# A change to a kernel

A Trainium2 kernel in raw Bass. Each change is traced through the code before it is run; then its result is given, and at the end why.

## The inputs

From the reference program:

~~~python
D_MODEL = 1024
BATCH = 1
SEQ = 256
DEPTH = 2
N_MEM = 256
D_MIX = D_MODEL
CONV_HEADS = 4
CONV_DIM = D_MIX // 4
CONV_WIDTH = 3
REC_HEADS = 4
REC_DIM = D_MIX // 2
REC_HEAD_DIM = REC_DIM // REC_HEADS
REC_EXPAND = 128
REC_FDIM = REC_HEADS * REC_EXPAND
CHUNK = 64
POOL_DIM = D_MIX - CONV_DIM - REC_DIM
POOL_WINDOWS = (2, 4, 8, 16)
POOL_GROUP = POOL_DIM // len(POOL_WINDOWS)
D_IN = 3 * CONV_DIM + 2 * REC_FDIM + 2 * REC_DIM + POOL_DIM
CA_HEADS = 4
CA_HEAD_DIM = D_MODEL // CA_HEADS
D_FF = 2816
ALPHA = (2.0 * DEPTH) ** 0.25
BETA = (8.0 * DEPTH) ** -0.25
LN_EPS = 1e-5
RMS_EPS = 1e-6
GRID_W = 64
CTX_LEN = 256
N_MIXERS = 2
N_HEADS = 8
N_KV_HEADS = 2
HEAD_DIM = D_MODEL // N_HEADS
KV_REP = N_HEADS // N_KV_HEADS
QKV_DIM = (N_HEADS + 2 * N_KV_HEADS) * HEAD_DIM
Q_BLOCK = 128
WINDOW = 128
ROPE_THETA = 10000.0
NEG_INF = -1e30
N_WINDOW_LAYERS = DEPTH // N_MIXERS
PEER_HEADS = 8
PEER_TOPK = 16
N_KEYS = 128
N_EXPERTS = N_KEYS * N_KEYS
PEER_QDIM = 256
def setup_inputs(seed=0):
    out = dict(first_inputs(seed))
    for name, value in second_inputs(seed + 1).items():
        if name != "x":
            out[name + "_2"] = value
    return out
def setup_inputs(seed=0):
    import zlib
    import numpy as np
    out = dict(_drawn_inputs(seed))
    spreads = {}
    factors = {'rec_norm_g': 8.0,
     'pool_scale': 7.025,
     'norm1_gain_2': 8.0,
     'norm2_gain_2': 4.326,
     'q_norm_gain_2': 8.0,
     'k_norm_gain_2': 8.0,
     'attn_sinks_2': 8.0}
    for name, (base, spread) in spreads.items():
        noise = np.random.default_rng([zlib.crc32(name.encode()), seed]).standard_normal(out[name].shape)
        drawn = base * np.exp(spread * noise) if base else spread * noise
        out[name] = __import__('jax').numpy.asarray(drawn.astype(out[name].dtype))
    for name, factor in factors.items():
        out[name] = (out[name] * factor).astype(out[name].dtype)
    return out
~~~

## The kernel

This version passes the check below. Parts that the changes do not touch are left out, as marked.

~~~python
from contextlib import ExitStack, contextmanager
import numpy as np
import concourse.bass as bass
from concourse import mybir
F32 = mybir.dt.float32
BF16 = mybir.dt.bfloat16
U32 = mybir.dt.uint32
U8 = mybir.dt.uint8
ALU = mybir.AluOpType
ACT = mybir.ActivationFunctionType
AX = mybir.AxisListType.X
P = 128
D = 1024
KT = D // P
T = 256
NB = T // P
L = 2
FT = 2816 // P
# ... lines 19 to 24 left out
CA_SCALE = 256.0 ** -0.5
# ... lines 26 to 29 left out
N_KEYS = 128
N_EXPERTS = N_KEYS * N_KEYS
PEER_H = 8
TOPK = 16
SLOTS = PEER_H * TOPK
# ... lines 35 to 43 left out
GR = 8
FT_STEP = 4
FT_TURNS = (FT - 2) // FT_STEP
# ... lines 47 to 52 stand in the diff
LEVEL_DOTS = 3
LATE_DOTS = SLOTS - FF_SLOTS - EARLY_DOTS - 8 * LEVEL_DOTS
MIX_SUMS = 8, 16, 16
assert sum(MIX_SUMS) + FF_SLOTS == SLOTS
# ... lines 57 to 61 left out
    at, out = 0, {}
# ... lines 63 to 68 left out
    def __init__(self, eng, refills=()):
        self.eng, self.refills, self.loops, self.count = eng, refills, [], {}
    def begin(self, name):
        return 0 if name in self.refills else AHEAD.get(name, 0)
    def now(self, sem, back=0):
        v = self.count.setdefault(sem.name, self.begin(sem.name)) - back
        for reg, per in self.loops:
            if per.get(sem.name):
                v = reg * per[sem.name] + v
        return v
    def skip(self, sem, by):
        self.count[sem.name] = self.count.get(sem.name, self.begin(sem.name)) + by
    def next(self, sem, by=1):
        self.skip(sem, by)
        return self.now(sem)
    def adds(self, sem, by=1):
        self.skip(sem, by)
        return by
# ... lines 87 to 97 left out
def program(nc, a, out):
    with ExitStack() as ctx:
        def sems(names):
            return [ctx.enter_context(nc.semaphore(n)) for n in names.split()]
        (consts_in, window_in, vecs_in, masks_in, x_in, mem_in, ctx_in, subk_in) = sems(
            "consts_in window_in vecs_in masks_in x_in mem_in ctx_in subk_in")
        (chunk_done, gate_done, up_done, down_done) = sems(
            "chunk_done gate_done up_done down_done")
# ... lines 106 to 119 left out
        (c_silu, c_rows_in, c_rows_silu, ada_used, ada_taken, ada_done, mods_done) = sems(
            "c_silu c_rows_in c_rows_silu ada_used ada_taken ada_done mods_done")
        (sq2_done, ms2_done, std2_done, norm2_done, mod2_done) = sems(
            "sq2_done ms2_done std2_done norm2_done mod2_done")
        (qkv_taken, qk_sq_done, qk_ms_done, qk_std_done, rot_done, rot_taken, roped) = sems(
# ... lines 125 to 138 stand in the diff
        def sb(name, cols, dt=F32):
            return ctx.enter_context(nc.sbuf_tensor(name, [P, cols], dt))
        def view(tile, at, *dims):
            n = int(np.prod(dims))
            names = [f"d{i}" for i in range(len(dims))]
            if len(dims) == 1:
                return tile[:, at:at + n]
            return tile[:, at:at + n].rearrange(f"p ({' '.join(names)}) -> p {' '.join(names)}",
                                                **dict(zip(names[1:], dims[1:])))
        x_t = view(sb("x_t", KT * T), 0, KT, T)
        mem_tile = sb("mem_t", KT * T)
        mem_t = view(mem_tile, 0, KT, T)
# ... lines 151 to 158 stand in the diff
        vals = view(vals_tile, 0, 4, GROUPS * P)
        cc, n_consts = columns(CONSTS)
# ... lines 161 to 166 left out
        cur = sb("cur", n_first)
        second = sb("second", n_second)
        subk = view(sb("subk", L * 2 * N_KEYS), 0, L, 2, N_KEYS)
# ... lines 170 to 175 stand in the diff
        wts = sb("wts", SLOTS)
        stage = sb("stage", TURN_SLOTS)
        c_rows = fw[:, 0, 0:2, :]
        ada_unread = fw[:, 1, 0, :]
        ada_cols = view(dots, 0, FIRST_ADA, 2)
        zeros = sb("zeros", 512, BF16)
        iota_b = sb("iota_b", TOPK, BF16)
        eps = sb("eps", 2)
        cond = sb("cond", 2 * KT)
        std = sb("std", T)
        stats = sb("stats", 64)
        lbs = sb("lbs", 32)
        arena = sb("arena", 19044)
# ... lines 189 to 191 left out
        ident, mean_d, rot = const("ident"), const("mean_d"), const("rot")
        cos, sin, restart, iota = const("cos"), const("sin"), const("restart"), const("iota")
        rcount = const("rcount", 2, T)
        def vec(tile, where, name, i=0, n=1):
# ... lines 196 to 218 left out
        silu = view(arena, 17444, 2, T)
        hidden = view(arena, 17956, 2, T)
# ... lines 221 to 233 stand in the diff
        pt = view(arena, 9216, 4, REP * P)
        o_t = view(arena, 11264, HEADS, T)
        pq_t = view(arena, 4096, 16, T)
        cand = view(arena, 8192, PEER_H, TOPK * TOPK)
        top_v = view(arena, 12288, 2 * PEER_H, TOPK)
        top_iu = arena[:, 12544:12800].bitcast(U32).rearrange("p (j k) -> p j k", k=TOPK)
        cand2 = view(arena, 12800, PEER_H, TOPK * TOPK)
# ... lines 241 to 249 stand in the diff
        ps_c = ctx.enter_context(nc.psum_tensor("ps_c", [P, 512], F32))
        ps_d = ctx.enter_context(nc.psum_tensor("ps_d", [P, 512], F32))
        acc_t = view(ps_a, 0, KT, T)
        block = ctx.enter_context(nc.Block())
        @block.sync
        def _(eng):
            sp = Lane(eng, ("chunk_done", "gate_done", "up_done", "down_done"))
# ... lines 257 to 310 left out
            chunk_loads(a["second_w"], LAYER_1 + ADA_CHUNKS + 8, 4)
            eng.wait_ge(chunk_done, sp.now(chunk_done))
# ... lines 313 to 319 stand in the diff
        def _(eng):
            po = Lane(eng, ("row_used",))
            G = nc.gpsimd
            def pause():
                eng.sem_inc(pool_pause, 1)
            def gather(table, where, at=0, n=SLOTS):
# ... lines 326 to 341 left out
            for j in range(FIRST_ADA):
                if j >= GR:
                    eng.wait_ge(ada_used, j - GR + 1)
                eng.dma_start(rows[:, j % GR, :], a["ada_rows"][j]).then_inc(ada_in[j % GR], 16)
            eng.wait_ge(ada_used, FIRST_ADA)
# ... lines 347 to 368 stand in the diff
            mm = nc.tensor.matmul
            def chunk(s):
# ... lines 371 to 380 left out
            def fm_group(c, bank, src, act_ready=None):
# ... lines 382 to 389 left out
            def tm_group(c, bank, src):
                w = [chunk((c + t) % WR) for t in range(2)]
                for b in range(NB):
                    for k in range(KT):
                        ins = mm(bank[:, b * T:(b + 1) * T], src[:, k, b * P:(b + 1) * P],
                                 w[k // 4][:, (k % 4) * T:(k % 4 + 1) * T], start=k == 0, stop=k == KT - 1)
                        if b == NB - 1 and k in (3, 7):
                            ins.then_inc(chunk_done, pe.adds(chunk_done))
# ... lines 398 to 419 left out
            def rms():
                mean_of(sq2, ps_c[:, 0:T], mean_d, sq2_done, 4).then_inc(ms2_done, pe.adds(ms2_done))
# ... lines 422 to 486 left out
            def peer_scores(l):
# ... lines 488 to 490 left out
                for b in range(NB):
                    for g in range(PQ_CHUNKS // WR):
# ... lines 493 to 501 left out
                        for t in range(WR):
# ... lines 503 to 507 left out
                            ins.then_inc(chunk_done, pe.adds(chunk_done))
                    eng.wait_ge(pq_taken, pe.next(pq_taken, 2))
                    if b:
                        eng.wait_ge(tm_taken, pe.next(tm_taken))
                    for j in range(2 * PEER_H):
                        ins = mm(ps_a[:, j * N_KEYS:(j + 1) * N_KEYS], pq_t[:, j, b * P:(b + 1) * P],
# ... lines 514 to 519 stand in the diff
                    for b in range(NB):
                        ins = nc.tensor.transpose(acc_t[:, k, b * P:(b + 1) * P], h_tm[:, b, k * P:(k + 1) * P], ident)
                ins.then_inc(po_tm_done, pe.adds(po_tm_done))
            eng.sem_inc(chunk_done, AHEAD["chunk_done"])
            eng.sem_inc(gate_done, AHEAD["gate_done"])
            eng.sem_inc(up_done, AHEAD["up_done"])
# ... lines 526 to 677 left out
            for l in range(L):
                rms()
                if l == 0:
                    finish()
                    eng.wait_ge(x_final, pe.next(x_final, KT))
                qkv([0, 1, 2, 3, 4], True)
                if l == 1:
                    eng.wait_ge(window_in, 16)
# ... lines 686 to 717 stand in the diff
                        scale=D / P, bias=eps[:, 1:2]).then_inc(qk_std_done, ac.adds(qk_std_done))
                for n, g in enumerate(groups):
                    bank = ps_b[:, (g % 2) * 512:(g % 2 + 1) * 512]
                    gain = second[:, sc_["q_gain" if g < 4 else "k_gain"][0] + l:][:, 0:1]
                    eng.wait_ge(chunk_done, ac.next(chunk_done, 2))
                    act(view(arena, 9216 + 512 * g, 512), bank, ACT.Square).then_inc(qk_sq_done, ac.adds(qk_sq_done))
                    act(view(arena, 4096 + 512 * g, 512), bank, ACT.Copy, scale=gain).then_inc(
                        qkv_taken, ac.adds(qkv_taken))
                    if n:
                        deviation(groups[n - 1])
# ... lines 728 to 734 stand in the diff
                    eng.wait_ge(s_max, ac.next(s_max))
                    if sink:
                        act(stats[:, 16:20], stats[:, 12:16], ACT.Exp).then_inc(sink_exp, ac.adds(sink_exp))
                    for r in range(REP):
                        ins = act(probs[u % 2][:, r, 0:n], ps_a[:, r * 512:r * 512 + n], ACT.Exp, scale=SCALE,
                                  bias=stats[:, 4 + r:5 + r], accum_out=stats[:, 8 + r:9 + r])
# ... lines 741 to 755 left out
            def peer_scores(src, l, who):
                ac.skip(chunk_done, WO_CHUNKS)
                rms(src, l, 1, who, x_added)
                for b in range(NB):
                    for g in range(PQ_CHUNKS // WR):
                        if b and g == 2:
# ... lines 762 to 765 left out
                            ins.then_inc(tm_taken, ac.adds(tm_taken))
                        eng.wait_ge(chunk_done, ac.next(chunk_done, WR))
                        act(pq_t[:, WR * g:WR * (g + 1), b * P:(b + 1) * P],
# ... lines 769 to 783 stand in the diff
                        eng.wait_ge(chunk_done, ac.next(chunk_done, WR))
                        act(ada_row[0:2, half, :], ps_b[0:2, half * 512:(half + 1) * 512], ACT.Copy).then_inc(
                            ada_taken, ac.adds(ada_taken))
            def peer_gelu():
                eng.wait_ge(dots_done, ac.next(dots_done))
                act(wts[:, :], dots[:, :], ACT.Gelu_apprx_tanh).then_inc(gelu_done, ac.adds(gelu_done))
# ... lines 790 to 836 left out
            with ac.loop(L, chunk_done=MIX_CHUNKS, up_done=2 * FT, silu_done=2 * FT, hidden_done=2 * FT,
# ... lines 838 to 888 left out
                for b in range(NB):
                    eng.wait_ge(cmax_done, ac.next(cmax_done))
                    for h in range(CA_H):
                        ins = act(ca_e[b][:, h, :], ps_a[:, b * 1024 + h * T:b * 1024 + (h + 1) * T], ACT.Exp,
                                  scale=CA_SCALE, bias=stats[:, 24 + 4 * b + h:25 + 4 * b + h],
                                  accum_out=stats[:, 32 + 4 * b + h:33 + 4 * b + h])
# ... lines 895 to 910 left out
            for l in range(L):
                if l == 0:
                    eng.wait_ge(h_done, ac.now(h_done))
# ... lines 914 to 931 stand in the diff
            V = nc.vector
            def bcast(ap, *shape):
                return ap.to_broadcast([P, *shape])
# ... lines 935 to 958 left out
            def rms(src):
                eng.wait_ge(std2_done, ve.next(std2_done))
                V.reciprocal(std[:, :], std[:, :]).then_inc(dve_step, ve.adds(dve_step))
                eng.wait_ge(dve_step, ve.now(dve_step))
                for j in range(4):
                    V.tensor_tensor(h2[:, 2 * j:2 * j + 2, :], src[:, 2 * j:2 * j + 2, :],
                                                         bcast(std[:, :].unsqueeze(1), 2, T), ALU.mult).then_inc(
                                                             norm2_done, ve.adds(norm2_done))
# ... lines 967 to 1024 left out
            def gated_add(x, ps, l, part, who, added, ready=None):
                for k in range(KT):
                    if ready is not None and k % 2 == 0:
                        eng.wait_ge(ready, ve.next(ready, 2))
                    V.scalar_tensor_tensor(x[:, k, :], ps[:, k, :], mods[:, l, 24 * part + 16 + k, who:who + 1],
                                           x[:, k, :], ALU.mult, ALU.add).then_inc(added, ve.adds(added))
            def best_step(step, values, left, top, at):
                if step == 2:
                    return V.match_replace(left, top[:, 0:8], values, LOWEST)
                src, best = (values, slice(0, 8)) if step < 2 else (left, slice(8, 16))
                if step in (0, 3):
# ... lines 1036 to 1074 stand in the diff
                elif part == 1:
                    for c in range(2):
                        V.tensor_tensor(flat[c], bcast(place[c][:, s0:s1].unsqueeze(2), s1 - s0, TOPK),
                                        bcast(iota_b[:, :].unsqueeze(1), s1 - s0, TOPK),
                                        ALU.is_equal).then_inc(dve_step, ve.adds(dve_step))
                elif part == 2:
                    for c in range(2):
                        V.tensor_tensor(matches[c], matches[c], bcast(ids[:, h0:h1, c, :].unsqueeze(2), n, TOPK, TOPK),
                                        ALU.mult).then_inc(dve_step, ve.adds(dve_step))
# ... lines 1084 to 1089 stand in the diff
                    eng.wait_ge(dve_step, ve.now(dve_step))
                    V.tensor_tensor(sel[3][:, s0:s1], sel[2][:, s0:s1], sel[1][:, s0:s1], ALU.add).then_inc(
# ... lines 1092 to 1122 stand in the diff
                eng.wait_ge(row_used, ve.now(row_used, 1))
                V.scalar_tensor_tensor(acc[s % 2], rows[:, s, :], 1.0, h, ALU.mult, ALU.mult,
                                       accum_out=out).then_inc(row_used, ve.adds(row_used))
# ... lines 1126 to 1133 left out
            def some_slots(summing, h, at, n, acc):
                for q in range(at, at + n):
                    if summing:
                        sum_slot(q % GR, wts[:, q:q + 1], acc, q < 2)
                    else:
                        dot_slot(q % GR, h, dots[:, q:q + 1], acc)
            def turn_begin(summing, i, at):
                eng.wait_ge(dve_step, ve.now(dve_step))
                if summing:
                    eng.wait_ge(row_used, ve.now(row_used))
                    V.tensor_copy(stage[:, :], wts[:, bass.ds(i * TURN_SLOTS + at, TURN_SLOTS)]).then_inc(
                        dve_step, ve.adds(dve_step))
                    eng.wait_ge(dve_step, ve.now(dve_step))
            def turn_slots(summing, h, at, n, acc):
                for q in range(at, at + n):
                    if summing:
                        sum_slot(q % GR, stage[:, q:q + 1], acc)
                    else:
                        dot_slot(q % GR, h, stage[:, q:q + 1], acc)
            def turn_end(summing, i, at):
                if not summing:
                    eng.wait_ge(row_used, ve.now(row_used))
                    V.tensor_copy(dots[:, bass.ds(i * TURN_SLOTS + at, TURN_SLOTS)], stage[:, :]).then_inc(
                        dve_step, ve.adds(dve_step))
            def phase_end(summing, out, acc):
# ... lines 1159 to 1162 left out
                else:
                    eng.wait_ge(dve_step, ve.now(dve_step))
                    V.tensor_copy(dots[:, 0:1], dots[:, 0:1]).then_inc(dots_done, ve.adds(dots_done))
            def weigh(gate):
                eng.wait_ge(gelu_done, ve.next(gelu_done))
# ... lines 1168 to 1237 stand in the diff
            V.memset(eps[:, 1:2], RMS_EPS).then_inc(eps_set, ve.adds(eps_set))
            eng.sem_inc(row_used, AHEAD["row_used"])
            eng.sem_inc(hidden_done, AHEAD["hidden_done"])
# ... lines 1241 to 1517 left out
            for l in range(L):
# ... lines 1519 to 1523 left out
                qk_norm(range(5), True, T)
                attention([0, 1, 2, 3], l == 1)
                project_out(x_t, l, 0)
# ... lines 1527 to 1537 stand in the diff
    t = np.arange(T)
    c = {"ident": np.eye(P), "mean_d": np.full((P, P), 1.0 / D)}
    rot = np.zeros((P, P))
# ... lines 1541 to 1546 left out
    half = P // 2
# ... lines 1548 to 1552 left out
    count = np.stack([np.minimum(t + 1, w) for w in (2, 4, 8, 16)]).astype(np.float32)
# ... lines 1554 to 1564 left out
def laid_out(x):
# ... lines 1566 to 1575 left out
    def act(v):
        return v.T.reshape(KT, P, T).transpose(1, 0, 2)
# ... lines 1578 to 1602 left out
    rows = lambda v: np.broadcast_to(v.reshape(1, -1), (P, v.size))
# ... lines 1604 to 1607 left out
    return dict(consts=consts, masks=masks, window=window, vecs1=np.concatenate(vecs1, 1),
                vecs2=np.concatenate([parts[n].reshape(P, -1) for n in SECOND], 1),
                x_t=act(x["x"][0]), mem_t=act(x["mem"][0]), ctx_t=act(x["ctx_2"][0]), ffn=np.concatenate(ffn),
                mix_w=np.concatenate(mixw), second_w=np.concatenate(secw),
# ... lines 1612 to 1618 stand in the diff
    nc = bacc.Bacc("TRN2", target_bir_lowering=False, num_devices=1)
    arrays, args = {}, {}
    for name, v in laid_out({n: np.asarray(v) for n, v in inputs.items()}).items():
# ... lines 1622 to 1629 left out
~~~

## The check

Each version is built for the chip and then run in the instruction-level simulator with its race detector on. The run must end, and the outputs must be finite and agree with the reference within bounds. A version can fail by a data race, a semaphore race, a deadlock, NaN or inf, wrong values, a read of memory that it has not written, or a refusal by the build. The simulator fills memory that was never written with NaN and refuses most reads of bytes that still belong to an earlier tile. The race detector takes semaphore waits and drains, with what follows from them, as order. Queue order serves between TensorE's matmuls and transposes, except in the row-tile case below; on another engine it does not order a compute instruction's write after an earlier compute instruction's read, whatever the distance. It also counts as data races, when nothing orders them, two engines on one PSUM bank and 32-partition quadrant, reads included; two matmuls from different row tiles of one tiling mode into one bank and quadrant; and two Pool instructions in which different Q7 cores both read or both write the same 16 partitions, the cores being counted from each operand's start partition. A wait on an engine's compute instruction covers its earlier compute instructions. Most reads of SBUF or PSUM bytes last written under another tensor's name are refused, padding included.

## Change 1, to the kernel above

~~~diff
--- before.py
+++ after.py
@@ -47,6 +47,16 @@
 TURN_SLOTS = 2 * GR
 FT_SLOTS = TURN_SLOTS // FT_STEP
 EARLY_TILES = 10
+PAIRS = 7
+DIAGS = 3
+N_PAIRS = NB * SLOTS
+PEER_PARTS = ((0, 0, 2, (0,) * 15),
+              (0, 2, 4, (0, 0, 1) * 5),
+              (0, 4, 8, (1,) * 5 + (1, 0) * 5),
+              (1, 0, 8, (2,) * 5 + (1,) * 10))
+CTX_RMS, CTX_MEAN, CTX_STD, CTX_NORM, CTX_MOD = (SLOTS + s for s in (12, 16, 20, 24, 26))
+CTX_QKV, CTX_TAKE, CTX_STATS, CTX_DEV, CTX_KEYS = (SLOTS + s for s in (30, 34, 38, 42, 46))
+ADD_FIRST = SLOTS + 6
 HEAD_SLOTS = GR
 FF_SLOTS = HEAD_SLOTS + TURN_SLOTS * FT_TURNS
 EARLY_DOTS = 8
@@ -125,14 +135,17 @@
             "qkv_taken qk_sq_done qk_ms_done qk_std_done rot_done rot_taken roped")
         (s_done, s_max, sink_exp, s_exp, s_prob, pt_done, pt_taken, pv_done, pv_taken, x_added) = sems(
             "s_done s_max sink_exp s_exp s_prob pt_done pt_taken pv_done pv_taken x_added")
-        (tm_done, tm_taken, pq_taken, sc_done, sc_taken, keys_used, top_ready, top_exp, idx_done) = sems(
-            "tm_done tm_taken pq_taken sc_done sc_taken keys_used top_ready top_exp idx_done")
+        (tm_done, tm_taken, pq_taken, sc_done, sc_taken, top_ready, top_exp, idx_done) = sems(
+            "tm_done tm_taken pq_taken sc_done sc_taken top_ready top_exp idx_done")
         (idx_now_done, row_used, dots_done, gelu_done, pout_done, po_tm_done, x_final) = sems(
             "idx_now_done row_used dots_done gelu_done pout_done po_tm_done x_final")
+        (pair_used, dot_done, slot_gelu, diag_done, block_done) = sems(
+            "pair_used dot_done slot_gelu diag_done block_done")
         (pool_pause, dve_pause, dve_step, stored) = sems(
             "pool_pause dve_pause dve_step stored")
         weights_in = sems(" ".join(f"weights_{s}" for s in range(WR)))
         rows_in = sems(" ".join(f"rows_{s}" for s in range(GR)))
+        pairs_in = sems(" ".join(f"pairs_{s}" for s in range(PAIRS)))
         ff_in = [sems(f"{part}_in_0 {part}_in_1") for part in ("gate", "up", "down")]
         ada_in = sems(" ".join(f"ada_in_{s}" for s in range(GR)))
         ff_done = [gate_done, up_done, down_done]
@@ -151,8 +164,10 @@
         window = view(mem_tile, 0, NB, T)
         ctx_t = view(sb("ctx_t", KT * T), 0, KT, T)
         h_tm = view(sb("h_tm", NB * D), 0, NB, D)
-        rows = view(sb("rows", GR * D), 0, GR, D)
-        fw = view(sb("fw", 2 * 3 * D), 0, 2, 3, D)
+        ring = sb("ring", PAIRS * 2 * D)
+        rows = view(ring, 0, GR, D)
+        fw = view(ring, GR * D, 2, 3, D)
+        pairs = view(ring, 0, PAIRS, 2, D)
         wring = view(sb("wring", WR * D), 0, WR, D)
         keys_t = view(sb("keys_t", GROUPS * 2 * T), 0, GROUPS, 2 * T)
         vals_tile = sb("vals", 4 * T)
@@ -170,6 +185,7 @@
         mods = view(sb("mods", L * 48 * 2), 0, L, 48, 2)
         gains = view(sb("gains", L * 2 * 8 * 2), 0, L, 2, 8, 2)
         idx = view(sb("idx", NB * SLOTS, U32), 0, NB, SLOTS)
+        idx_v = vals_tile[:, 2 * T:3 * T].bitcast(U32).rearrange("p (b s) -> p b s", s=SLOTS)
         idx_now = view(sb("idx_now", 2 * GR, U32), 0, 2, GR)
         gates = view(sb("gates", NB * SLOTS), 0, NB, SLOTS)
         dots = sb("dots", SLOTS)
@@ -221,13 +237,14 @@
         sq2 = view(arena, 0, KT, T)
         probs = [view(arena, at, REP, 2 * T) for at in (0, 13312)]
         over_sum = [view(arena, 15360 + 512 * i, REP, P) for i in range(2)]
-        pscore = view(arena, 0, 2 * PEER_H, N_KEYS)
+        pscore = [view(arena, 2048 * b, 2 * PEER_H, N_KEYS) for b in range(NB)]
         h2 = view(arena, 2048, KT, T)
         top_i = arena[:, 10240:10368].bitcast(BF16).rearrange("p (j k) -> p j k", k=TOPK)
         place = [arena[:, 10368 + 64 * c:10432 + 64 * c].bitcast(BF16) for c in range(2)]
         top_sc = [view(arena, 10496 + 128 * b, PEER_H, TOPK) for b in range(NB)]
         sel = [view(arena, 10752 + 128 * i, SLOTS) for i in range(4)]
         pos_u = arena[:, 11520:11904].bitcast(U32)
+        diags = view(arena, 11904, DIAGS, P)
         qk_raw = view(arena, 4096, 10, T)
         qk_n = view(arena, 6656, 10, T)
         qk_r = view(arena, 9216, 10, T)
@@ -241,9 +258,7 @@
         onehot = [arena[:, at:at + D].bitcast(BF16).rearrange("p (h k a) -> p h k a", k=TOPK, a=TOPK)
                   for at in (8192, 12800)]
         pscore2 = view(arena, 14848, 2 * PEER_H, N_KEYS)
-        acc_second = [view(arena, 16896 + D * i, D) for i in range(2)]
-        list_now = [arena[:, 4096:5120], arena[:, 5120:6144], arena[:, 6144:6208],
-                    arena[:, 6208:6272].bitcast(U32)]
+        products = [view(arena, 16896 + D * i, D) for i in range(2)]
         ada_row = view(arena, 16896, 2, 512)
         ps_a = ctx.enter_context(nc.psum_tensor("ps_a", [P, 2048], F32))
         ps_b = ctx.enter_context(nc.psum_tensor("ps_b", [P, 1024], F32))
@@ -313,7 +328,7 @@
             eng.dma_start(window, a["window"]).then_inc(window_in, 16)
             chunk_loads(a["second_w"], LAYER_1 + ADA_CHUNKS, SECOND_CHUNKS)
             chunk_loads(a["second_w"], LAYER_1 + ADA_CHUNKS + PQ_AT, PQ_CHUNKS)
-            eng.wait_ge(x_final, sp.next(x_final, 3 * KT))
+            eng.wait_ge(x_final, sp.next(x_final, KT + L * NB * KT))
             eng.dma_start(out, x_t).then_inc(stored, 16)
             eng.wait_ge(stored, 16)
         @block.gpsimd
@@ -347,22 +362,28 @@
             pause()
             slots = dict(row_used=2 * SLOTS, idx_now_done=4 * SLOTS // (2 * GR),
                          **{f"rows_{s}": 64 * SLOTS // (2 * GR) for s in range(GR)})
+            rows_of_tables = a["peer_uv"].rearrange("n (c d) -> (n c) d", c=2)
             with po.loop(L, idx_done=1, **slots) as l:
                 eng.wait_ge(idx_done, po.next(idx_done))
                 pause()
-                where = idx[:, bass.ds(l, 1), :].rearrange("p a s -> p (a s)")
-                gather(a["peer_u"], where)
-                gather(a["peer_v"], where)
-            with po.loop(L, idx_done=3, **{k: 2 * v for k, v in slots.items()}):
-                for half in range(2):
-                    eng.wait_ge(idx_done, po.next(idx_done))
-                    pause()
-                    gather(a["peer_u"], idx[:, 0, :], half * (SLOTS // 2), SLOTS // 2)
-                gather(a["peer_v"], idx[:, 0, :])
-                eng.wait_ge(idx_done, po.next(idx_done))
-                pause()
-                gather(a["peer_u"], idx[:, 1, :])
-                gather(a["peer_v"], idx[:, 1, :])
+                gather(rows_of_tables, idx[:, bass.ds(l, 1), :].rearrange("p a s -> p (a s)"))
+                gather(rows_of_tables, idx_v[:, bass.ds(l, 1), :].rearrange("p a s -> p (a s)"))
+            eng.wait_ge(row_used, po.now(row_used))
+            for done in ff_done:
+                eng.wait_ge(done, po.next(done, L * 2 * FT))
+            for l in range(L):
+                for n in range(N_PAIRS):
+                    b, s = n // SLOTS, n % SLOTS
+                    if (b, s) in [(part[0], part[1] * TOPK) for part in PEER_PARTS]:
+                        eng.wait_ge(idx_done, po.next(idx_done))
+                        pause()
+                    if l or n >= PAIRS:
+                        eng.wait_ge(pair_used, po.next(pair_used))
+                    slot = (l * N_PAIRS + n) % PAIRS
+                    G.indirect_dma_start(
+                        pairs[:, slot, :, :].rearrange("p c d -> p (c d)"), None, a["peer_uv"],
+                        bass.IndirectOffsetOnAxis(ap=idx[:, b, s:s + 1], axis=0)).then_inc(
+                            pairs_in[slot], po.adds(pairs_in[slot], 16))
         @block.tensor
         def _(eng):
             pe = Lane(eng)
@@ -514,6 +535,34 @@
                                  subk[:, l, j % 2, :], start=True, stop=True)
                     ins.then_inc(sc_done, pe.adds(sc_done))
                 eng.wait_ge(sc_taken, pe.next(sc_taken))
+            def weighted_sums(l):
+                def ctx_piece(n):
+                    if n == CTX_MEAN:
+                        rms()
+                    elif n == CTX_QKV:
+                        fm_group(8, ps_b[:, 0:512], h2, mod_ready)
+                        tm_group(2, ps_b[:, 512:1024], h2)
+                    elif n == CTX_STATS:
+                        eng.wait_ge(qk_sq_done, pe.next(qk_sq_done))
+                        mm(ps_d[:, :], mean_d, view(arena, 9216 + 512 * 4, 512), start=True, stop=True).then_inc(
+                            qk_ms_done, pe.adds(qk_ms_done))
+                        eng.wait_ge(qkv_taken, pe.next(qkv_taken, 2))
+                        pe.skip(qk_std_done, 1)
+                for n in range(N_PAIRS):
+                    b = n // SLOTS
+                    if n % SLOTS == 0:
+                        for j in range(2):
+                            mm(ps_a[:, b * D + j * 512:b * D + (j + 1) * 512], zeros[:, 0:P], zeros[:, :], start=True,
+                               stop=False, skip_group_check=True)
+                    at = l * N_PAIRS + n
+                    eng.wait_ge(diag_done, pe.next(diag_done))
+                    for k in range(KT):
+                        ins = mm(ps_a[:, b * D + k * P:b * D + (k + 1) * P], pairs[:, at % PAIRS, 1, k * P:(k + 1) * P],
+                                 diags[:, at % DIAGS, :], start=False, stop=n % SLOTS == SLOTS - 1,
+                                 skip_group_check=True)
+                    ins.then_inc(pair_used, pe.adds(pair_used))
+                    if l == 0:
+                        ctx_piece(n)
             def finish():
                 eng.wait_ge(pout_done, pe.next(pout_done, NB))
                 for k in range(KT):
@@ -686,32 +735,36 @@
                 attention([0, 1, 2, 3], l == 1)
                 project_out()
                 peer_scores(l)
+                weighted_sums(l)
                 if l == 0:
-                    rms()
-                    qkv([4], False)
                     eng.wait_ge(roped, pe.next(roped))
-                finish()
         @block.scalar
         def _(eng):
             ac = Lane(eng)
             def act(out, in_, func, **k):
                 return nc.scalar.activation(out, in_, func, **k)
-            def rms(src, l, part, who, ready=None):
+            def squares(src, ready=None):
                 for j in range(4):
                     if ready is not None:
                         eng.wait_ge(ready, ac.next(ready, 2))
                     act(
                         sq2[:, 2 * j:2 * j + 2, :], src[:, 2 * j:2 * j + 2, :], ACT.Square).then_inc(
                             sq2_done, ac.adds(sq2_done))
+            def deviation():
                 eng.wait_ge(ms2_done, ac.next(ms2_done))
                 act(std[:, :], ps_c[:, 0:T], ACT.Sqrt, bias=eps[:, 1:2]).then_inc(std2_done, ac.adds(std2_done))
+            def modulate(l, part, who):
                 for k in range(KT):
                     if k % 2 == 0:
                         eng.wait_ge(norm2_done, ac.next(norm2_done))
                     act(h2[:, k, :], h2[:, k, :], ACT.Identity, scale=gains[:, l, part, k, who:who + 1],
                                             bias=mods[:, l, 24 * part + k, who:who + 1]).then_inc(
                                                 mod2_done, ac.adds(mod2_done))
-            def qkv(l, groups, first_block):
+            def rms(src, l, part, who, ready=None):
+                squares(src, ready)
+                deviation()
+                modulate(l, part, who)
+            def qkv(l, groups, first_block, deviations=True):
                 def deviation(g):
                     eng.wait_ge(qk_ms_done, ac.next(qk_ms_done))
                     act(view(arena, 9216 + 512 * g, 512), ps_a[:, (g % 2) * 512:(g % 2 + 1) * 512], ACT.Sqrt,
@@ -728,7 +781,8 @@
                 eng.wait_ge(chunk_done, ac.next(chunk_done, 2))
                 act(view(vals_tile, first_block * T, 512), ps_b[:, 512:1024], ACT.Copy).then_inc(
                     qkv_taken, ac.adds(qkv_taken))
-                deviation(groups[-1])
+                if deviations:
+                    deviation(groups[-1])
             def attention(blocks, sink):
                 n, units = len(blocks) * P, NB * GROUPS
                 def exps(u):
@@ -769,15 +823,41 @@
                             ps_b[:, (g % 2) * 512:(g % 2 + 1) * 512].rearrange("p (j t) -> p j t", t=P),
                             ACT.Copy).then_inc(pq_taken, ac.adds(pq_taken))
                     eng.wait_ge(sc_done, ac.next(sc_done))
-                    if b:
-                        eng.wait_ge(keys_used, ac.next(keys_used))
                     for j in range(4):
-                        ins = act(pscore[:, 4 * j:4 * j + 4, :], ps_a[:, j * 512:(j + 1) * 512], ACT.Copy)
+                        ins = act(pscore[b][:, 4 * j:4 * j + 4, :], ps_a[:, j * 512:(j + 1) * 512], ACT.Copy)
                     ins.then_inc(sc_taken, ac.adds(sc_taken))
-                ac.skip(keys_used, 1)
-            def top_exps(b):
+            def top_exps(b, h0=0, h1=PEER_H):
                 eng.wait_ge(top_ready, ac.next(top_ready))
-                act(top_sc[b], top_sc[b], ACT.Exp).then_inc(top_exp, ac.adds(top_exp))
+                act(top_sc[b][:, h0:h1, :], top_sc[b][:, h0:h1, :], ACT.Exp).then_inc(top_exp, ac.adds(top_exp))
+            def weighted_sums(l):
+                def gelus(n0, n1):
+                    for n in range(n0, n1):
+                        eng.wait_ge(dot_done, ac.next(dot_done))
+                        act(wts[:, n % SLOTS:n % SLOTS + 1], dots[:, n % SLOTS:n % SLOTS + 1],
+                            ACT.Gelu_apprx_tanh).then_inc(slot_gelu, ac.adds(slot_gelu))
+                        if l == 0:
+                            ctx_piece(n)
+                def ctx_piece(n):
+                    if n == CTX_RMS:
+                        eng.wait_ge(x_final, ac.now(x_final))
+                        squares(ctx_t)
+                    elif n == CTX_STD:
+                        deviation()
+                    elif n == CTX_MOD:
+                        modulate(1, 0, 1)
+                    elif n == CTX_TAKE:
+                        qkv(1, [4], 0, False)
+                    elif n == CTX_DEV:
+                        eng.wait_ge(qk_ms_done, ac.next(qk_ms_done))
+                        act(view(arena, 9216 + 512 * 4, 512), ps_d[:, :], ACT.Sqrt, scale=D / P,
+                            bias=eps[:, 1:2]).then_inc(qk_std_done, ac.adds(qk_std_done))
+                at = 0
+                for b, h0, h1, after in PEER_PARTS:
+                    gelus(at, at + sum(after[:10]))
+                    top_exps(b, h0, h1)
+                    gelus(at + sum(after[:10]), at + sum(after))
+                    at += sum(after)
+                gelus(at, N_PAIRS)
             def ada(n):
                 with ac.loop(n // (2 * WR), chunk_done=2 * WR, ada_taken=2):
                     for half in range(2):
@@ -914,18 +994,12 @@
                     rms(x_t, 0, 0, 0)
                     ac.skip(x_final, KT)
                 else:
+                    ac.skip(x_final, KT)
                     rms(x_t, l, 0, 0, x_final)
                 qkv(l, range(5), 2)
                 attention([0, 1, 2, 3], l == 1)
                 peer_scores(x_t, l, 0)
-                top_exps(0)
-                peer_gelu()
-                top_exps(1)
-                if l == 0:
-                    eng.wait_ge(x_final, ac.now(x_final))
-                    rms(ctx_t, 1, 0, 1)
-                    qkv(1, [4], 0)
-                peer_gelu()
+                weighted_sums(l)
         @block.vector
         def _(eng):
             ve = Lane(eng, ("down_done",))
@@ -1036,39 +1110,34 @@
                     return V.max(top[:, best], src)
                 return V.max_index(at[:, best], top[:, best], src)
             places = pos_u[:, 0:SLOTS].rearrange("p (h k) -> p h k", k=TOPK)
-            key_lists = (pscore, pscore2, top_v, top_iu)
+            key_lists = [(pscore[b], pscore2, top_v, top_iu) for b in range(NB)]
             sum_lists = [(cand, cand2, top_sc[b], places) for b in range(NB)]
             def sums_of_best(h0, h1):
                 eng.wait_ge(dve_step, ve.now(dve_step))
-                ins = V.tensor_copy(top_i[:, 2 * h0:2 * h1, :], top_iu[:, 2 * h0:2 * h1, :])
-                if h1 == PEER_H:
-                    ins.then_inc(keys_used, ve.adds(keys_used))
-                else:
-                    ins.then_inc(dve_step, ve.adds(dve_step))
+                V.tensor_copy(top_i[:, 2 * h0:2 * h1, :], top_iu[:, 2 * h0:2 * h1, :]).then_inc(
+                    dve_step, ve.adds(dve_step))
                 halves = top_v.rearrange("p (h c) a -> p h c a", c=2)
                 V.tensor_tensor(cand[:, h0:h1, :].rearrange("p h (a b) -> p h a b", b=TOPK),
                                 bcast(halves[:, h0:h1, 0, :].unsqueeze(3), h1 - h0, TOPK, TOPK),
                                 bcast(halves[:, h0:h1, 1, :].unsqueeze(2), h1 - h0, TOPK, TOPK),
                                 ALU.add).then_inc(dve_step, ve.adds(dve_step))
-                eng.wait_ge(keys_used, ve.now(keys_used))
             ID_PARTS = 5
-            def expert_ids(l, b, part, h0=0, h1=PEER_H):
+            def expert_ids(l, b, part, h0=0, h1=PEER_H, split=False):
                 n, s0, s1 = h1 - h0, h0 * TOPK, h1 * TOPK
                 ids = top_i.rearrange("p (h c) a -> p h c a", c=2)
                 matches = [o[:, h0:h1] for o in onehot]
                 flat = [o.rearrange("p h k a -> p (h k) a") for o in matches]
                 eng.wait_ge(dve_step, ve.now(dve_step))
                 if part == 0:
-                    if h1 == PEER_H:
-                        V.tensor_copy(stats[:, 0:8], top_sc[b][:, :, 0]).then_inc(dve_step, ve.adds(dve_step))
+                    V.tensor_copy(stats[:, h0:h1], top_sc[b][:, h0:h1, 0]).then_inc(dve_step, ve.adds(dve_step))
                     V.tensor_scalar(pos_u[:, SLOTS + s0:SLOTS + s1], pos_u[:, s0:s1], 4, None,
                                     ALU.logical_shift_right).then_inc(dve_step, ve.adds(dve_step))
                     V.tensor_scalar(pos_u[:, 2 * SLOTS + s0:2 * SLOTS + s1], pos_u[:, s0:s1], 15, None,
                                     ALU.bitwise_and).then_inc(dve_step, ve.adds(dve_step))
                     eng.wait_ge(dve_step, ve.now(dve_step))
-                    if h1 == PEER_H:
-                        V.tensor_tensor(top_sc[b], top_sc[b], bcast(stats[:, 0:8].unsqueeze(2), PEER_H, TOPK),
-                                        ALU.subtract).then_inc(top_ready, ve.adds(top_ready))
+                    V.tensor_tensor(top_sc[b][:, h0:h1, :], top_sc[b][:, h0:h1, :],
+                                    bcast(stats[:, h0:h1].unsqueeze(2), n, TOPK),
+                                    ALU.subtract).then_inc(top_ready, ve.adds(top_ready))
                     for c in range(2):
                         V.tensor_copy(place[c][:, s0:s1], pos_u[:, (1 + c) * SLOTS + s0:(1 + c) * SLOTS + s1]).then_inc(
                             dve_step, ve.adds(dve_step))
@@ -1084,6 +1153,18 @@
                 elif part == 3:
                     for c in range(2):
                         V.tensor_reduce(sel[c][:, s0:s1], flat[c], AX, ALU.add).then_inc(dve_step, ve.adds(dve_step))
+                elif split:
+                    V.tensor_scalar(sel[2][:, s0:s1], sel[0][:, s0:s1], 2.0 * N_KEYS, 2.0 * l * N_EXPERTS, ALU.mult,
+                                    ALU.add).then_inc(dve_step, ve.adds(dve_step))
+                    eng.wait_ge(dve_step, ve.now(dve_step))
+                    V.scalar_tensor_tensor(sel[3][:, s0:s1], sel[1][:, s0:s1], 2.0, sel[2][:, s0:s1], ALU.mult,
+                                           ALU.add).then_inc(dve_step, ve.adds(dve_step))
+                    eng.wait_ge(dve_step, ve.now(dve_step))
+                    V.tensor_scalar(sel[2][:, s0:s1], sel[3][:, s0:s1], 1.0, None, ALU.add).then_inc(
+                        dve_step, ve.adds(dve_step))
+                    V.tensor_copy(idx[:, b, s0:s1], sel[3][:, s0:s1]).then_inc(dve_step, ve.adds(dve_step))
+                    eng.wait_ge(dve_step, ve.now(dve_step))
+                    V.tensor_copy(idx_v[:, b, s0:s1], sel[2][:, s0:s1]).then_inc(idx_done, ve.adds(idx_done))
                 else:
                     V.tensor_scalar(sel[2][:, s0:s1], sel[0][:, s0:s1], float(N_KEYS), float(l * N_EXPERTS), ALU.mult,
                                     ALU.add).then_inc(dve_step, ve.adds(dve_step))
@@ -1092,31 +1173,32 @@
                         dve_step, ve.adds(dve_step))
                     eng.wait_ge(dve_step, ve.now(dve_step))
                     V.tensor_copy(idx[:, b, s0:s1], sel[3][:, s0:s1]).then_inc(idx_done, ve.adds(idx_done))
-            def search_keys(step, h0, h1):
+            def search_keys(step, b, h0, h1):
                 eng.wait_ge(dve_step, ve.now(dve_step))
                 for j in range(2 * h0, 2 * h1):
-                    best_step(step, *(v[:, j, :] for v in key_lists)).then_inc(dve_step, ve.adds(dve_step))
+                    best_step(step, *(v[:, j, :] for v in key_lists[b])).then_inc(dve_step, ve.adds(dve_step))
             def search_sums(step, b, h0, h1):
                 eng.wait_ge(dve_step, ve.now(dve_step))
                 for h in range(h0, h1):
                     best_step(step, *(v[:, h, :] for v in sum_lists[b])).then_inc(dve_step, ve.adds(dve_step))
-            def top_experts(l, b, h1=PEER_H):
+            def top_experts(l, b):
                 eng.wait_ge(sc_taken, ve.next(sc_taken))
                 for step in range(5):
-                    search_keys(step, 0, h1)
-                sums_of_best(0, h1)
+                    search_keys(step, b, 0, PEER_H)
+                sums_of_best(0, PEER_H)
                 for step in range(5):
-                    search_sums(step, b, 0, h1)
+                    search_sums(step, b, 0, PEER_H)
                 for part in range(ID_PARTS):
-                    expert_ids(l, b, part, 0, h1)
-            def gate_experts(b):
-                gate = gates[:, b, :].rearrange("p (h k) -> p h k", k=TOPK)
+                    expert_ids(l, b, part, split=True)
+            def gate_experts(b, h0=0, h1=PEER_H):
+                gate = gates[:, b, :].rearrange("p (h k) -> p h k", k=TOPK)[:, h0:h1, :]
+                total, over = stats[:, 8 + h0:8 + h1], stats[:, 16 + h0:16 + h1]
                 eng.wait_ge(top_exp, ve.next(top_exp))
-                V.tensor_reduce(stats[:, 8:16], top_sc[b], AX, ALU.add).then_inc(dve_step, ve.adds(dve_step))
-                eng.wait_ge(dve_step, ve.now(dve_step))
-                V.reciprocal(stats[:, 16:24], stats[:, 8:16]).then_inc(dve_step, ve.adds(dve_step))
-                eng.wait_ge(dve_step, ve.now(dve_step))
-                V.tensor_tensor(gate, top_sc[b], bcast(stats[:, 16:24].unsqueeze(2), PEER_H, TOPK),
+                V.tensor_reduce(total, top_sc[b][:, h0:h1, :], AX, ALU.add).then_inc(dve_step, ve.adds(dve_step))
+                eng.wait_ge(dve_step, ve.now(dve_step))
+                V.reciprocal(over, total).then_inc(dve_step, ve.adds(dve_step))
+                eng.wait_ge(dve_step, ve.now(dve_step))
+                V.tensor_tensor(gate, top_sc[b][:, h0:h1, :], bcast(over.unsqueeze(2), h1 - h0, TOPK),
                                 ALU.mult).then_inc(dve_step, ve.adds(dve_step))
             def dot_slot(s, h, out, acc):
                 eng.wait_ge(rows_in[s], ve.next(rows_in[s], 16))
@@ -1168,70 +1250,66 @@
                 V.tensor_tensor(wts[:, :], wts[:, :], gate, ALU.mult).then_inc(dve_step, ve.adds(dve_step))
                 eng.wait_ge(dve_step, ve.now(dve_step))
             per_turn = dict(row_used=TURN_SLOTS, dve_step=1, **{f"rows_{s}": 16 * TURN_SLOTS // GR for s in range(GR)})
-            def plain_turns(summing, b, at):
-                with ve.loop((SLOTS - at) // TURN_SLOTS, **per_turn) as i:
-                    turn_begin(summing, i, at)
-                    turn_slots(summing, h_tm[:, b, :], 0, TURN_SLOTS, acc_second)
-                    turn_end(summing, i, at)
-            def search_turns(summing, h, at, lists, count, size):
-                n, width = 4, (size, size, TOPK, TOPK)
-                with ve.loop(count // n, **per_turn | dict(dve_step=4 + 5 * n)) as i:
-                    turn_begin(summing, i, at)
-                    now = [t[:, 0:n * w].rearrange("p (j k) -> p j k", j=n) for t, w in zip(list_now, width)]
-                    V.tensor_copy(now[0], lists[0][:, bass.ds(i * n, n), :]).then_inc(dve_step, ve.adds(dve_step))
+            def gated_add_block(l, b):
+                for k in range(KT):
+                    tokens = x_t[:, k, b * P:(b + 1) * P]
+                    V.scalar_tensor_tensor(tokens, ps_a[:, b * D + k * P:b * D + (k + 1) * P],
+                                           mods[:, l, 40 + k, 0:1], tokens, ALU.mult, ALU.add).then_inc(
+                                               x_final, ve.adds(x_final))
+            def weighted_sums(l):
+                def dot(n):
+                    at = l * N_PAIRS + n
+                    arrived = pairs_in[at % PAIRS]
+                    eng.wait_ge(arrived, ve.next(arrived, 16))
+                    if at >= 2:
+                        eng.wait_ge(dot_done, ve.now(dot_done, 1))
+                    V.scalar_tensor_tensor(products[n % 2], pairs[:, at % PAIRS, 0, :], 1.0, h_tm[:, n // SLOTS, :],
+                                           ALU.mult, ALU.mult, accum_out=dots[:, n % SLOTS:n % SLOTS + 1]).then_inc(
+                                               dot_done, ve.adds(dot_done))
+                def diag(n):
+                    at, s = l * N_PAIRS + n, n % SLOTS
+                    eng.wait_ge(slot_gelu, ve.next(slot_gelu))
+                    if at >= DIAGS:
+                        eng.wait_ge(pair_used, ve.next(pair_used))
+                    V.tensor_scalar(diags[:, at % DIAGS, :], ident, wts[:, s:s + 1], gates[:, n // SLOTS, s:s + 1],
+                                    ALU.mult, ALU.mult).then_inc(diag_done, ve.adds(diag_done))
+                def slots(n0, n1):
+                    for n in range(n0, n1):
+                        dot(n)
+                        if n:
+                            diag(n - 1)
+                        if l == 0 and n == CTX_NORM:
+                            rms(ctx_t)
+                        if l == 0 and n == CTX_KEYS:
+                            qk_norm([4], False, 0)
+                        if n == ADD_FIRST:
+                            eng.wait_ge(pair_used, ve.now(pair_used, -(DIAGS - (ADD_FIRST - SLOTS))))
+                            gated_add_block(l, 0)
+                at = 0
+                for b, h0, h1, after in PEER_PARTS:
+                    if h0 == 0:
+                        eng.wait_ge(sc_taken, ve.next(sc_taken))
                     for step in range(5):
-                        eng.wait_ge(dve_step, ve.now(dve_step))
-                        eng.sem_inc(dve_pause, 1)
-                        for q in range(n):
-                            best_step(step, *(t[:, q, :] for t in now)).then_inc(dve_step, ve.adds(dve_step))
-                        turn_slots(summing, h, 3 * step, 3 if step < 4 else TURN_SLOTS - 12, acc_second)
-                    eng.wait_ge(dve_step, ve.now(dve_step))
-                    for t, from_now in zip(lists[2:], now[2:]):
-                        V.tensor_copy(t[:, bass.ds(i * n, n), :], from_now).then_inc(dve_step, ve.adds(dve_step))
-                    turn_end(summing, i, at)
-                return at + TURN_SLOTS * (count // n)
-            def first_block_peer(l):
-                h, h0 = h_tm[:, 0, :], PEER_H // 2
-                for step in range(5):
-                    search_keys(step, h0, PEER_H)
-                sums_of_best(h0, PEER_H)
-                eng.wait_ge(tm_taken, ve.next(tm_taken))
-                for step in range(5):
-                    search_sums(step, 0, h0, PEER_H)
-                    some_slots(False, h, 2 * step, 2, acc_second)
-                for part in range(ID_PARTS):
-                    expert_ids(l, 0, part, h0, PEER_H)
-                    some_slots(False, h, 10 + part, 1, acc_second)
-                some_slots(False, h, 15, 1, acc_second)
-                eng.wait_ge(sc_taken, ve.next(sc_taken))
-                done = search_turns(False, h, TURN_SLOTS, key_lists, 2 * PEER_H, N_KEYS)
-                gate_experts(0)
-                plain_turns(False, 0, done)
-                phase_end(False, h, acc_second)
-                sums_of_best(0, PEER_H)
-                weigh(gates[:, 0, :])
-                some_slots(True, h, 0, TURN_SLOTS, acc_second)
-                done = search_turns(True, h, TURN_SLOTS, sum_lists[1], PEER_H, TOPK * TOPK)
-                eng.wait_ge(row_used, ve.now(row_used))
-                for part in range(ID_PARTS):
-                    expert_ids(l, 1, part)
-                    some_slots(True, h, done + 3 * part, 3 if part < 4 else TURN_SLOTS - 12, acc_second)
-                plain_turns(True, 0, done + TURN_SLOTS)
-                gate_experts(1)
-                phase_end(True, h, acc_second)
-            def second_block_peer(l):
-                h = h_tm[:, 1, :]
-                if l == 0:
-                    rms(ctx_t)
-                plain_turns(False, 1, 0)
-                phase_end(False, h, acc_second)
-                if l == 0:
-                    ve.skip(chunk_done, 4)
-                    qk_norm([4], False, 0)
-                weigh(gates[:, 1, :])
-                some_slots(True, h, 0, TURN_SLOTS, acc_second)
-                plain_turns(True, 1, TURN_SLOTS)
-                phase_end(True, h, acc_second)
+                        search_keys(step, b, h0, h1)
+                        slots(at, at + after[step])
+                        at += after[step]
+                    sums_of_best(h0, h1)
+                    for step in range(5):
+                        search_sums(step, b, h0, h1)
+                        slots(at, at + after[5 + step])
+                        at += after[5 + step]
+                    for part in range(ID_PARTS):
+                        expert_ids(l, b, part, h0, h1)
+                        slots(at, at + after[10 + part])
+                        at += after[10 + part]
+                    gate_experts(b, h0, h1)
+                    eng.wait_ge(dve_step, ve.now(dve_step))
+                    if (b, h0) == (0, 0):
+                        eng.wait_ge(tm_taken, ve.next(tm_taken))
+                slots(at, N_PAIRS)
+                diag(N_PAIRS - 1)
+                eng.wait_ge(pair_used, ve.now(pair_used, -DIAGS))
+                gated_add_block(l, 1)
             V.memset(zeros[:, :], 0.0).then_inc(zeros_set, ve.adds(zeros_set))
             V.memset(eps[:, 0:1], LN_EPS).then_inc(dve_step, ve.adds(dve_step))
             eng.wait_ge(dve_step, ve.now(dve_step))
@@ -1527,11 +1605,7 @@
                 eng.wait_ge(x_added, ve.now(x_added))
                 rms(x_t)
                 ve.skip(chunk_done, NB * PQ_CHUNKS)
-                top_experts(l, 0, PEER_H // 2)
-                first_block_peer(l)
-                second_block_peer(l)
-                eng.wait_ge(po_tm_done, ve.next(po_tm_done))
-                gated_add(x_t, acc_t, l, 1, 0, x_final)
+                weighted_sums(l)
                 eng.wait_ge(x_final, ve.now(x_final))
 DVE_STEPS = 74
 def shape_constants():
@@ -1612,7 +1686,7 @@
                 ada_rows=row_chunks(x["ada_w_2"][0][:, FIRST_ADA * P:]),
                 c_rows=np.broadcast_to(np.stack([x["c_2"][0], x["c_ctx_2"]]), (P, 2, D)),
                 subk=x["peer_sub_keys_2"].transpose(3, 0, 1, 2),
-                peer_u=x["peer_u_2"].reshape(-1, D), peer_v=x["peer_v_2"].reshape(-1, D))
+                peer_uv=np.concatenate([x["peer_u_2"], x["peer_v_2"]], 2).reshape(-1, 2 * D))
 def kernel(**inputs):
     import concourse.bacc as bacc
     from concourse.bass_utils import run_bass_kernel_spmd
~~~

### Trace

1. The diff, hunk by hunk.
- Constants: `PAIRS = 7`, `DIAGS = 3`, `PEER_PARTS`, and the `CTX_*` slots 140, 144, 148, 152, 154, 158, 162, 166, 170, 174; `ADD_FIRST` = 134.
- Semaphores: `keys_used` goes; `pair_used dot_done slot_gelu diag_done block_done` and seven `pairs_in` come.
- Buffers: `rows`, `fw` and `pairs` become views of `ring`; `idx_v` lies in `vals_tile`; `pscore` is one view per block; `diags` is new; `products` takes the place of `acc_second`; `list_now` goes.
- SP: the last `x_final` count.
- Pool: gathers from `peer_uv`, plus a pair loop.
- PE: `weighted_sums` into `ps_a`, with the context's norm and K/V placed between slots.
- ACT: `rms` is split; `top_exps` takes heads; per-slot gelu; context pieces.
- DVE: per-head `expert_ids` and `gate_experts`, a split index, and `weighted_sums` in place of `first_block_peer`, `second_block_peer` and the final `gated_add`.
- Host: `peer_uv`.

2. Space. `ring` has 7·2·1024 = 14336 columns. The old `rows` (8192) and `fw` (6144) add to 14336, so there is no growth. `diags` spans 11904–12288, between the end of `pos_u` and the start of `top_v`. `products` begins at 16896, where `pscore2` ends. `pscore[1]` covers 2048–4096, the bytes of `h2`.

3. Does ACT write `pscore[1]` while PE still reads `h2`? ACT waits `sc_done` of block 1, and PE issues those scores after the block's query matmuls. The order holds.

4. Tables. The concatenation on axis 2 gives rows (u, v) of 2048. `"n (c d) -> (n c) d"` puts u at row 2n and v at 2n+1. The split path forms 2·128·a + 2·b + 2·l·16384, then adds 1. The values stay below 2^24, so fp32 holds them exactly. `idx_done` sits on the `idx_v` copy, after a wait that covers the `idx` copy.

5. Could `qkv(0, ..., 2)` write `vals` columns 512–1024 over `idx_v` too early? PE runs `finish()`, which waits `pout_done`, before the layer's qkv chunks, and ACT waits those chunks. The context sums have consumed every gather by then.

6. Pair ring. Pool gathers 0–6 freely. Gather 7 waits `pair_used >= 1`; gather 256 waits 250, meaning pairs 0–249 are used, and its slot (256 mod 7 = 4) last held pair 249. PE's use of a pair follows `diag(n)`, which DVE issues after `dot(n)`, so the u half has been read as well. The earlier `po.now(row_used)` may leave the last rows of the old ring uncovered because of the head start, but the first pair gather also waits `idx_done` from DVE, behind those sums. The totals of `ff_done` depend on left-out lines.

7. Per-slot chain. `dot(n)` waits for all dots except the previous one, so `products[n % 2]` is free. `diag(3)` waits `pair_used >= 1`, and slot 0 of `diags` is free. After n = 134 the DVE count is 131; back is -(3-6) = 3, giving 128, exactly block 0. At the end 253 + 3 = 256. In layer 1 the values are 387 - 3 = 384 and 509 + 3 = 512. Block 0's add reads banks 0 and 1 of `ps_a` while PE works in banks 2 and 3.

8. Does the interleave lock? The slots issued during searches are 0 + 5 + 10 + 20 = 35. Slots 0–31 use heads 0–1 and 32–34 use head 2, both already indexed and gated. ACT runs the first ten entries' gelus, then `top_exps`, matching where DVE posts `top_ready`. No cycle appears.

9. Accumulation. A zero matmul with `start=True` opens each whole bank, and the 128-column products follow with `start=False`. The Trainium skill's PSUM page says a `first_mm` matmul clears a whole bank's bits and later ones add where the bit is set; here there is one opener per bank, so nothing is cleared midway.

10. `x_final`: 8 for the context, then 16 per layer, 40 in all, as SP waits. ACT at layer 1 skips 8 to 16, then waits 18, 20, 22, 24, which are block 1's adds. These agree.

11. Context pieces. ACT squares at 140, PE means at 144, ACT takes the root at 148, DVE norms at 152, ACT modulates at 154, PE projects at 158. The PE calls are `fm_group(8, ...)` and `tm_group(2, ...)`. ACT's `qkv(1, [4], 0, False)` waits `chunk_done` by 2 and 2, so the context K/V still adds 4 to `chunk_done`.

12. Does every lane that counts `chunk_done` take in those 4? ACT does, through `next(chunk_done, 2)` twice. DVE's count came from the removed `second_block_peer`: `ve.skip(chunk_done, 4)` stood just before `qk_norm([4], False, 0)`. The new code at `CTX_KEYS` calls only `qk_norm([4], False, 0)`. The DVE layer loop keeps `ve.skip(chunk_done, NB * PQ_CHUNKS)`, which shows that DVE still tracks the running total, and no printed DVE line restores the 4.

13. Where does the shortage bite? In layer 1, at `project_out(x_t, l, 0)`. Its body is left out, but `gated_add` has `ready`, waited `ve.next(ready, 2)` at k = 0, 2, 4, 6, or 8 in all. ACT skips `WO_CHUNKS` of `chunk_done` in `peer_scores`, so ACT does not consume them. Those lines fit DVE waiting on `chunk_done` for the projection. Let B be the true count before layer 1's projection. DVE should wait B+2, B+4, B+6, B+8. With its count 4 short it waits B-2, B, B+2, B+4. The first two hold before any projection chunk is done, so `x_t` tiles 0–3 can be added from `acc_t` while PE writes that part of `ps_a`. Tiles 4–7 also go 4 chunks early.

14. Could another wait cover it? The later `eng.wait_ge(x_added, ve.now(x_added))` is DVE's own counter. PE's projection follows attention's last outputs, so waits made during attention do not reach the projection matmuls. In layer 0 nothing is short, because the 4 arise only afterwards. The Trainium skill's PSUM page says a TensorE write and a VectorE read in one bank and quadrant at once collide.

15. Remaining places. `sums_of_best` lost its `keys_used` wait, but `search_sums` opens with a `dve_step` wait. `wts` and `dots` columns come round 128 slots later, behind `dot_done` and `slot_gelu`.

16. Weighing. The slot pipeline's counts close. The one fault is the lost DVE skip of 4, which leaves layer 1's projection reads of `ps_a` unordered with PE's writes on every schedule. Wrong values would follow, but the race detector should meet the unordered access first. The doubt is the left-out body of `project_out`. A data race is forecast.

Verdict before the run: it fails with a data race (chance of passing: 14 in 100).

### Result

The version produced NaN or inf.

~~~text
NonfiniteError: dt.float32@x_t_set:[[2048, 128], [1, 512]]_acted has 8128 nonfinite elements, 12.40234375%
~~~

## Trying a fix

Steps 12 and 13 found this: DVE's `chunk_done` count is 4 short. The stale `ps_a[:, 0:512]` likely holds masked scores near -1e30, added to `x_t` tiles 0–1. Squaring (`_acted`) overflows; 8128 is 128·127/2, one triangle. The repair restores the skip.

~~~diff
--- before.py
+++ after.py
@@ -1282,4 +1282,5 @@
                             rms(ctx_t)
                         if l == 0 and n == CTX_KEYS:
+                            ve.skip(chunk_done, 4)
                             qk_norm([4], False, 0)
                         if n == ADD_FIRST:
~~~

The skip gives DVE the same total as ACT, so layer 1's projection waits become B+2 to B+8 and each `x_t` tile is added after its matmuls. The skip emits no instruction and takes no space. The risk is a second fault that this early stop hid: layer 1's pair ring, its accumulation in `ps_a` and the last `x_final` waits have not yet run. The printed counts of these close, which favours a pass. Chance of passing: 73 in 100.

The patched version passed the check.

The run confirms that restoring the 4 lets the version pass; the patched version was not run on a chip. The body of `project_out` is left out, so the places of its waits are inferred; that the lost count is the fault rests on the pass with this one line added. That `ps_a` held masked scores stays likely, since no run tested it and the line that applies the mask is not printed. The patch cures the fault, adds no instruction, and gives up neither an overlap nor a part of the change. The printed code shows no second place to mend.

## Why change 1 failed

The rule comes from `Lane` in the code: before a lane takes a target for a semaphore from `next` or `now`, its total must include the increments that come earlier, also those that it did not wait for, unless `begin` leaves them out on purpose or `back` makes up for them, because the target is built from that total. Before the change, `ve.skip(chunk_done, 4)` in `second_block_peer` kept DVE's total right past the context's K/V. A chip could read stale scores too, since its engines are ordered only by semaphores (not run).

The trace in hindsight. Steps 12 and 13 reached the cause: "no printed DVE line restores the 4", with waits of B-2, B, B+2, B+4. The forecast failed in step 16: "the race detector should meet the unordered access first". That order of checks was assumed; an unordered read and a nonfinite value can come from the same lines, and the message reports only the second.

Step 13 treated the early reads as overlap with PE's writes and did not ask what `ps_a` held before them. `exps` in `attention` points to it: full 512-column score banks, each matching two tiles of `acc_t`. With `NEG_INF = -1e30` among the constants and `ACT.Square` as the next reader of `x_t`, an overflow could have been weighed against a race, though the line that applies the mask is not printed.

Step 8's 35 slots, step 7's counts and step 10's totals hold on recount. The patched version's pass shows no second fault.

To carry over. When a removed block carried a counter skip and the increments that it stood for remain, put the skip back at any place after that lane's last wait that must not count them and before its next wait that must. If a wait then falls short, check what the buffer held before and what its next reader does with those values.
